# Transformer block: windowed pooling, attention, and a top-four mixture of 32 experts

A Trainium2 kernel in raw Bass, and a series of changes to it. Each change is traced through the code, then its result is given.

The kernel normalizes 512 tokens, mixes them through pooling and attention, adds the projected result to `xs`, and normalizes again into router logits and `h2_rows`. A loop over `njobs` then runs expert jobs of two to four 32-slot chunks, highest chunk first: Pool gathers rows into `xg`, VectorE transposes them into `xT`, TensorE multiplies by the gate and up units in `ring`, VectorE and ScalarE apply a clamped SwiGLU, and TensorE multiplies `aT` by the `w_down` units. Pool scatters `yb` to `y_rows`, while SP refills each weight unit of `ring` once `units_used`, `gu_done` or `dn_done` reports its last read. After the loop the four expert rows of each token are weighted by `gates`, summed into `xs`, and normalized a last time. All order between engines comes from hand-written semaphores; in the loop their chunk counts are read from the table `jobs_i`, and `njobs_i` gives the number of jobs.

## The inputs

The reference program's inputs, by name, type and shape:

~~~text
x: float32 [1, 512, 1024]
norm1_g: float32 [1, 1024]
w_in: float32 [1, 1024, 2560]
pool_w: float32 [1, 4, 64, 64]
pool_scale: float32 [1, 256]
rel_bias: float32 [32, 12]
w_out: float32 [1, 1024, 1024]
norm2_g: float32 [1, 1024]
router_w: float32 [1, 1024, 32]
router_b: float32 [1, 32]
w_gate_up: float32 [1, 32, 1024, 2048]
b_gate_up: float32 [1, 32, 2048]
w_down: float32 [1, 32, 1024, 1024]
b_down: float32 [1, 32, 1024]
final_g: float32 [1024]
~~~

## The kernel

This version passes the check below. Parts that the changes do not touch are left out, as marked.

~~~python
import math
from contextlib import ExitStack
import concourse.bass as bass
import numpy as np
from concourse import mybir
F32 = mybir.dt.float32
F16 = mybir.dt.float16
I32 = mybir.dt.int32
U32 = mybir.dt.uint32
ALU = mybir.AluOpType
ACT = mybir.ActivationFunctionType
AX = mybir.AxisListType
P = 128
D = 1024
S = 512
TT = S // P
KT = D // P
POOL_W = 256
WINDOWS = (2, 4, 8, 16)
PG = POOL_W // 4
HEADS = 12
DH = 64
PAIRS = HEADS // 2
ATT_W = HEADS * DH
BUCKETS = 32
MAX_DIST = 2048
BRANCHES = ((128, 1), (512, 4), (2048, 16))
E = 32
TOPK = 4
FF = 1024
EPS = 1e-5
LIMIT = 7.0
ALPHA = 1.702
MASKED = -1e30
CH = 32
NCH = P // CH
Q = D // 4
UNIT = 2048
RING = 18
SLOTS = 12
MIX_RING = 12
MIXR = KT * S + 64
WORK = 12288
IN_UNITS = 10
OUT_UNITS = 4
PRE = IN_UNITS + OUT_UNITS
JOB_UNITS = 12
FREED = JOB_UNITS - 2
LEAST = 2
AHEAD = NCH - 1
JOBS_MAX = 49
COUNT_MAX = 2 + NCH * JOBS_MAX
FAR = 4096
SKIP = 16384
RLEN = 640
C_ID, C_TRI, C_ONE = 0, 128, 256
C_IOTA = 384
C_TOK = 416
C_CNT = 432
C_INVW = 464
C_SKIPJ = 466
C_PART = 467
C_TOK4 = 468
C_FIRST = 472
C_AFTER = 473
C_END = C_AFTER + 49
ROWS = 5
def bucket_of(dist):
    exact = BUCKETS // 2
    nf = np.maximum(dist, 1).astype(np.float32)
    large = exact + (np.log(nf / np.float32(exact)) / np.float32(math.log(MAX_DIST / exact))
                     * np.float32(BUCKETS - exact)).astype(np.int32)
    return np.where(dist < exact, dist, np.minimum(large, BUCKETS - 1))
# ... lines 74 to 100 left out
def tri(i):
    return i * (i + 1) // 2
def program(nc, x, w_in, w_out, norm1, norm2, final_g, rel_bias, pool_w, pool_scale, router_w,
# ... lines 104 to 106 left out
    bias_by_dist = nc.dram_tensor("bias_by_dist", [HEADS, RLEN], F32).ap()
    h2_rows = nc.dram_tensor("h2_rows", [S * 4, Q], F32).ap()
    y_rows = nc.dram_tensor("y_rows", [S * TOPK * 4, Q], F32).ap()
    with ExitStack() as ctx:
        def sb(name, shape, dt=F32):
            return ctx.enter_context(nc.sbuf_tensor(name, shape, dt))
        def sem(name):
            return ctx.enter_context(nc.semaphore(name))
        bank = [ctx.enter_context(nc.psum_tensor(f"bank{i}", [P, 512], F32)) for i in range(8)]
# ... lines 116 to 168 left out
        jcol = work[:, o + 1280:o + 1296]
        jdiag = work[:, o + 1296:o + 1296 + ROWS * JOBS_MAX]
        jobs_f = sb("jobs_f", [P, ROWS, JOBS_MAX])
        jobs_i = sb("jobs_i", [P, ROWS, JOBS_MAX], I32)
        njobs_i = sb("njobs_i", [P, 1], I32)
        ahead = sb("ahead", [16, 2, 4])
        gu = work[:, 8128:9152].rearrange("p (b n) -> p b n", b=2)
        sg = work[:, 11568:12080].rearrange("p (b n) -> p b n", b=2)
        bt = gain[:, 0:3 * Q]
        act_q = [gain[:, 3 * Q:D], work[:, 9152:9152 + Q]]
        yb = hT[:, 6:8, :].rearrange("p a (c n) -> p (a c) n", c=2)
        final_gain = ring[:, MIX_RING, 0:D]
        hot = work[:, 10240:11264].bitcast(F16).rearrange("p (t n) -> p t n", t=TT)
        slot = work[:, 11264:11520].bitcast(F16)
        pcol = work[:, 11520:11528].bitcast(F16)[:, 0:3 * TT].rearrange("p (t n) -> p t n", t=TT)
        idx_t = work[:, 11536:11544].rearrange("p (c n) -> p c n", c=NCH)
        idx_g = work[:, 11552:11556].bitcast(U32)
        idx_s = work[:, 11560:11564].bitcast(U32)
        xg = hT[:, 0:2, :].rearrange("p a (c n) -> p (a c) n", c=2)
        xT = hT[:, 2:4, :].rearrange("p a (c n) -> p (a c) n", c=2)
        aT = hT[:, 4:6, :].rearrange("p a (c n) -> p (a c) n", c=2)
        cst_in, small_in, gain_in = sem("cst_in"), sem("small_in"), sem("gain_in")
        x_in = [sem(f"x_in{t}") for t in range(TT)]
        mix_full = [sem(f"mix_full{s}") for s in range(MIX_RING)]
        unit_full = [sem(f"unit_full{u}") for u in range(JOB_UNITS)]
        units_used = sem("units_used")
        eps_set, table_in = sem("eps_set"), sem("table_in")
        ssq_done = sem("ssq_done")
# ... lines 197 to 234 left out
        gathered_first, gathered = sem("gathered_first"), sem("gathered")
        x_done = sem("x_done")
        bias_zero, bias_in, bias_spread = sem("bias_zero"), sem("bias_in"), sem("bias_spread")
        gu_done = sem("gu_done")
        gu_read = sem("gu_read")
        gate_clamped, up_clamped = sem("gate_clamped"), sem("up_clamped")
        prod_done, sig_done = sem("prod_done"), sem("sig_done")
        actq_done, act_done = sem("actq_done"), sem("act_done")
        dn_done, y_done = sem("dn_done"), sem("y_done")
        scattered = sem("scattered")
        y_in = [[sem(f"y_in{t}_{a}") for a in range(2)] for t in range(TT)]
        sum_done, fin_done, out_done = sem("sum_done"), sem("fin_done"), sem("out_done")
        pstep = sem("pstep")
        waited_sp, waited_pool, waited_dve = sem("waited_sp"), sem("waited_pool"), sem("waited_dve")
        def mix_slot(n):
            return (n + MIX_RING - IN_UNITS + KT) % MIX_RING
        block = ctx.enter_context(nc.Block())
        @block.sync
        def _(sp):
            for t in range(TT):
                sp.dma_start(xs[:, t, :], xv[t]).then_inc(x_in[t], 16)
                if t == 0:
                    sp.dma_start(cst[:, :], consts).then_inc(cst_in, 16)
            for n in range(PRE):
                if n >= MIX_RING:
                    sp.wait_ge(proj_done, 2 * (n - MIX_RING + 1))
                s = mix_slot(n)
                if n < IN_UNITS:
                    src = w_in[n]
                else:
                    a = (n - IN_UNITS) * 2 * P
                    src = w_out[a:a + 2 * P, :].rearrange("(k p) n -> p k n", p=P)
                dst = ring[:, s, :] if n < IN_UNITS else ring[:, s, :].rearrange("p (k n) -> p k n", k=2)
                sp.dma_start(dst, src).then_inc(mix_full[s], 16)
                if n == 1:
                    for dst, src in ((relb[0:BUCKETS, :], rel_bias), (sel_sb, selector), (rw[:, :, :], router_w),
                                     (rb[:, :], router_b), (pw[:, :, :], pool_w),
                                     (pscale[:, :], pool_scale)):
                        sp.dma_start(dst, src).then_inc(small_in, 16)
            def wait_read(job, u, low):
                if u == KT - 1:
                    sp.wait_ge(gu_done, low + AHEAD)
                elif u == JOB_UNITS - 1:
                    sp.wait_ge(dn_done, low + AHEAD)
                else:
                    sp.wait_ge(units_used, job * FREED + (u + 1 - (u >= KT)))
            def load_unit(e, u):
                if u < KT:
                    src = w_gate_up[bass.ds(e, 1)].rearrange("e (p k) n -> (e k) p n", p=P)[u]
                else:
                    src = w_down[bass.ds(e, 1)].rearrange("e (p u k) n -> (e u) p (k n)", p=P, k=2)[u - KT]
                dst = ring[:, u, :]
                sp.dma_start(dst, src).then_inc(unit_full[u], 16)
            def load_job(e, job, low):
                for u in range(JOB_UNITS):
                    wait_read(job - 1, u, low)
                    sp.sem_inc(waited_sp, 1)
                    sp.wait_ge(unit_full[u], job * 16)
                    sp.sem_inc(waited_sp, 1)
                    load_unit(e, u)
            for n in range(KT):
                sp.wait_ge(proj_done, 2 * (IN_UNITS - KT + n + 1))
                load_unit(0, n)
# ... lines 298 to 309 left out
            sp.sem_inc(waited_sp, 1)
            sp.wait_ge(dn_done, total + AHEAD)
            yv = y_rows.rearrange("(t p r) q -> t p (r q)", t=TT, p=P)
            for t in range(TT):
                for a in range(2):
                    sp.dma_start(ring[:, 3 * t + a, :], yv[t][:, a * UNIT:(a + 1) * UNIT]).then_inc(y_in[t][a], 16)
            for t in range(TT):
                for a in range(2):
                    c = slice(a * D // 2, (a + 1) * D // 2)
                    sp.wait_ge(fin_done, 2 * t + a + 1)
                    sp.dma_start(outv[t][:, c], ring[:, 3 * t + 2, c]).then_inc(out_done, 16)
            sp.wait_ge(out_done, 16 * TT * 2)
        @block.tensor
        def _(pe):
            pe.sem_inc(gu_done, 2 + AHEAD)
            pe.sem_inc(dn_done, 2 + AHEAD)
            pe.wait_ge(cst_in, 16)
            def transposes(src, groups):
                for g in range(2):
                    if groups >= 2:
                        pe.wait_ge(tr_act if g == 0 else tr_dve, groups // 2)
                    for k in range(4):
                        mm = pe.transpose(bank[4 + g][:, k * P:(k + 1) * P],
                                          src[:, (4 * g + k) * P:(4 * g + k + 1) * P], ident)
                    mm.then_inc(tr_done, 1)
# ... lines 335 to 340 left out
            def projection_bank():
                n = groups[0]
                groups[0] += 1
                if n >= 2:
                    pe.wait_ge(proj_act, n - 1)
                return bank[n % 2]
            def project_unit(unit):
                pe.wait_ge(mix_full[mix_slot(unit)], 16)
                for half in range(2):
                    w = ring[:, mix_slot(unit), :].rearrange("p (k n) -> p k n", k=KT)
                    b = projection_bank()
                    for k in range(KT):
                        mm = pe.matmul(b[:, :], w[:, k, half * P:(half + 1) * P], hT[:, k, :],
                                       start=(k == 0), stop=(k == KT - 1))
                        if k == KT - 1:
                            mm.then_inc(proj_done, 1)
                        if k % 4 == 3:
                            yield
            def project_values(unit):
                pe.wait_ge(mix_full[mix_slot(unit)], 16)
                w = ring[:, mix_slot(unit), :].rearrange("p (k n) -> p k n", k=KT)
                for tp in range(2):
                    b = projection_bank()
                    for half in range(2):
                        t = 2 * tp + half
                        for k in range(KT):
                            mm = pe.matmul(b[:, half * 256:(half + 1) * 256], hT[:, k, t * P:(t + 1) * P], w[:, k, :],
                                           start=(k == 0), stop=(k == KT - 1))
                    mm.then_inc(proj_done, 1)
            def scores(pr, i):
                n = TT * pr + i
                if n >= 1:
                    pe.wait_ge(score_read, n)
                else:
                    pe.wait_ge(r_copied, 2)
                for h in range(2):
                    r = slice(h * DH, (h + 1) * DH)
                    mm = pe.matmul(bank[2 + h][:, 0:(i + 1) * P], qk[r, pr % 2, 0, i * P:(i + 1) * P],
                                   qk[r, pr % 2, 1, 0:(i + 1) * P], start=True, stop=True)
                mm.then_inc(score_done, 1)
            def flip(pr, i):
                n = TT * pr + i
                pe.wait_ge(norm_done, 2 * (n + 1))
                if n >= 1:
                    pe.wait_ge(pt_dve, n)
                    pe.wait_ge(pt_act, n)
                for h in range(2):
                    for kb in range(i + 1):
                        a = (tri(i) + kb) * P
                        mm = pe.transpose(bank[4 + h][:, kb * P:(kb + 1) * P], prob[:, h, a:a + P], ident)
                mm.then_inc(pt_done, 1)
            def values(pr, i):
# ... lines 393 to 403 left out
                if i == TT - 1:
                    mm.then_inc(pv_done, 1)
            def project_out(t, n, ks):
                b = bank[2 * (t % 2) + n][:, :]
                for k in ks:
# ... lines 409 to 470 left out
            def flip_h2(t):
                pe.wait_ge(h_done, TT + t + 1)
                transposes(hbuf[:, t % 2, :], 2 * (TT + t))
            def route(t):
                pe.wait_ge(tr_act, TT + t + 1)
                pe.wait_ge(tr_dve, TT + t + 1)
                if t >= 1:
                    pe.wait_ge(lg_copied, t)
                out_ = bank[6][:, t * E:(t + 1) * E]
                for k in range(KT):
                    pe.matmul(out_, hT[:, k, t * P:(t + 1) * P], rw[:, k, :], start=(k == 0), stop=False)
                pe.matmul(out_, ones[0:1, :], rb[:, :], start=False, stop=True).then_inc(lg_done, 1)
# ... lines 483 to 515 left out
            def indices(job):
                pe.wait_ge(hot_done, job + 1)
                for c in range(NCH):
                    for t in range(TT):
                        mm = pe.matmul(bank[7][:, 4 * c:4 * c + 3], hot[:, t, c * P:(c + 1) * P], pcol[:, t, :],
                                       start=(t == 0), stop=(t == TT - 1))
                mm.then_inc(idx_mm, 1)
            indices(0)
            pe.wait_ge(jdiag_done, 1)
            pe.matmul(bank[1][:, 0:ROWS * JOBS_MAX], ones, jdiag, start=True, stop=True).then_inc(jobs_mm, 1)
            pe.wait_ge(jobs_done, 2)
            def run_job(job, chunks, before_job, low):
                def gate_step(c, k):
                    w = ring[:, k, :].rearrange("p (g n) -> p g n", g=2)
                    for j in range(4):
                        mm = pe.matmul(bank[c][j * CH:(j + 1) * CH, :].rearrange("p (g n) -> p g n", g=2),
                                       xT[:, c, k * CH:(k + 1) * CH], w[:, :, j * Q:(j + 1) * Q],
                                       start=(k == 0), stop=(k == KT - 1), tile_position=(0, j * CH))
                    if k == KT - 1:
                        mm.then_inc(gu_done, 1)
                    elif c == 0:
                        mm.then_inc(units_used, 1)
                def gates_together(chunk_list):
                    for k in range(KT // 2):
                        pe.wait_ge(unit_full[k], job * 16 + 16)
                        for c in chunk_list:
                            if k == 0:
                                pe.wait_ge(y_done, before_job + (AHEAD - 1 if c else AHEAD))
                            gate_step(c, k)
                def gate_rest(c):
                    for k in range(KT // 2, KT):
                        if c > 0:
                            pe.wait_ge(unit_full[k], job * 16 + 16)
                        gate_step(c, k)
                def down(c, ks):
                    pe.wait_ge(act_done, low + (AHEAD - c))
                    for k in ks:
                        u = KT + k // 2
                        if c > 0 and k % 2 == 0:
                            pe.wait_ge(unit_full[u], job * 16 + 16)
                        w = ring[:, u, (k % 2) * D:(k % 2 + 1) * D]
                        for j in range(4):
                            mm = pe.matmul(bank[c][j * CH:(j + 1) * CH, 0:Q], aT[:, c, k * CH:(k + 1) * CH],
                                           w[:, j * Q:(j + 1) * Q], start=(k == 0), stop=(k == KT - 1),
                                           tile_position=(0, j * CH))
                        if k == KT - 1:
                            mm.then_inc(dn_done, 1)
                        elif c == 0 and k % 2 == 1:
                            mm.then_inc(units_used, 1)
                every = range(KT)
                indices(job + 1)
                pe.wait_ge(x_done, job + 1)
                with pe.If(chunks > 2):
                    with pe.If(chunks > 3):
                        gates_together((3, 2, 1, 0))
                        gate_rest(3)
                    with pe.Else():
                        gates_together((2, 1, 0))
                    gate_rest(2)
                with pe.Else():
                    gates_together((1, 0))
                gate_rest(1)
                gate_rest(0)
                with pe.If(chunks > 2):
                    with pe.If(chunks > 3):
                        down(3, every)
                    down(2, every)
                down(1, every)
                down(0, every)
            njobs = pe.value_load(njobs_i[0:1, 0:1], min_val=E, max_val=JOBS_MAX - 2)
            with pe.Fori(0, njobs) as job:
                run_job(job, pe.value_load(jobs_i[0:1, 2, bass.ds(job, 1)], min_val=LEAST, max_val=NCH),
                        pe.value_load(jobs_i[0:1, 3, bass.ds(job, 1)], min_val=2, max_val=COUNT_MAX),
                        pe.value_load(jobs_i[0:1, 3, bass.ds(job + 1, 1)], min_val=4, max_val=COUNT_MAX))
        @block.scalar
        def _(act):
            act.sem_inc(sig_done, 2 + AHEAD)
            act.dma_start(gain[:, :], norm1.partition_broadcast(P)).then_inc(gain_in, 16)
            act.wait_ge(eps_set, 1)
            act.activation(st[:, 17:18], eps, ACT.Sqrt).then_inc(table_in, 1)
            def square(src, n):
                act.activation(sq_junk, src, ACT.Square, accum_out=ssq[:, n % TT:n % TT + 1]).then_inc(ssq_done, 1)
            def root(n, k):
                act.activation(rstd[:, n % TT:n % TT + k], ssq[:, n % TT:n % TT + k], ACT.Sqrt,
                               bias=eps, scale=1.0 / D).then_inc(sqrt_done, k)
            for t in range(TT):
                act.wait_ge(x_in[t], 16)
                square(xs[:, t, :], t)
                act.wait_ge(ssq_done, t + 1)
                root(t, 1)
            for t in range(TT):
                act.wait_ge(tr_done, 2 * t + 1)
                act.activation(hT[:, 0:4, t * P:(t + 1) * P], bank[4][:, :].rearrange("p (k s) -> p k s", k=4),
                               ACT.Copy).then_inc(tr_act, 1)
            act.wait_ge(h_done, TT)
            act.dma_start(gain[:, :], norm2.partition_broadcast(P)).then_inc(gain_in, 16)
            copies = [0]
            def copy_group(dst, width, scale=1.0):
                n = copies[0]
                copies[0] += 1
                act.wait_ge(proj_done, n + 1)
                src = bank[n % 2][:, :]
                if width:
                    src = src.rearrange("p (t c) -> p t c", c=width)
                act.activation(dst, src, ACT.Copy, scale=scale).then_inc(proj_act, 1)
            def copy_q(pr):
                copy_group(qk[:, pr % 2, 0, :], 0, DH ** -0.5)
            def copy_k(pr):
                copy_group(qk[:, pr % 2, 1, :], 0)
# ... lines 625 to 632 left out
            for it in range(PAIRS + 1):
# ... lines 634 to 657 left out
                if it >= 1:
                    act.wait_ge(pv_done, it)
                    act.activation(mixT[:, 1 + it, :], bank[6][:, :], ACT.Copy).then_inc(att_out, 1)
            def copy_h2(t):
                act.wait_ge(tr_done, 2 * (TT + t) + 1)
                act.activation(hT[:, 0:4, t * P:(t + 1) * P], bank[4][:, :].rearrange("p (k s) -> p k s", k=4),
                               ACT.Copy).then_inc(tr_act, 1)
            def sum_squares2(t):
                act.wait_ge(x2_done, t + 1)
                act.wait_ge(ssq_done, TT + t)
                square(xs[:, t, :], TT + t)
                act.wait_ge(ssq_done, TT + t + 1)
                root(TT + t, 1)
# ... lines 671 to 678 left out
            act.wait_ge(gate_in, 1)
            act.activation(gates, gates, ACT.Exp).then_inc(gate_exp, 1)
            def load_bias(e):
                act.dma_start(bias_row[0:P:CH, :], biases[bass.ds(e * 4, 4), :])\
                    .then_inc(bias_in, 16)
# ... lines 684 to 687 left out
            with act.Fori(0, njobs) as job:
# ... lines 689 to 691 left out
                def sigmoid(c):
                    act.wait_ge(gate_clamped, low + (AHEAD - c))
                    act.activation(sg[:, c % 2, :], gu[:, c % 2, 0:Q], ACT.Sigmoid, scale=ALPHA)\
                        .then_inc(sig_done, 1)
                act.wait_ge(bias_spread, job + 1)
                load_bias(e)
                with act.If(chunks > 2):
                    with act.If(chunks > 3):
                        sigmoid(3)
                    sigmoid(2)
                sigmoid(1)
                sigmoid(0)
            total = act.value_load(jobs_i[0:1, 3, bass.ds(njobs, 1)], min_val=4, max_val=COUNT_MAX)
            act.wait_ge(bias_in, njobs * 16 + 16)
            act.wait_ge(dn_done, total + AHEAD)
            act.dma_start(final_gain, final_g.partition_broadcast(P)).then_inc(gain_in, 16)
            for t in range(TT):
                act.wait_ge(sum_done, t + 1)
                act.wait_ge(ssq_done, 2 * TT + t)
                square(xs[:, t, :], 2 * TT + t)
                act.wait_ge(ssq_done, 2 * TT + t + 1)
                root(2 * TT + t, 1)
        @block.gpsimd
        def _(pool):
            steps = [0]
            def link(ins):
                ins.then_inc(pstep, 1)
                steps[0] += 1
                pool.wait_ge(pstep, steps[0])
# ... lines 721 to 729 left out
            def load_table(pr):
                src = bass.AP(bias_by_dist.tensor, 2 * pr * RLEN, [[1, P], [RLEN, 2], [1, S]])
                pool.dma_start(btab[:, pr % 2, :, :], src).then_inc(bt_in[pr % 2], 16)
            load_table(0)
            load_table(1)
# ... lines 735 to 750 left out
            for pr in range(PAIRS):
                for i in range(TT):
# ... lines 753 to 755 left out
                    for h in range(2):
                        pv = prob[:, h, a:a + (i + 1) * P]
                        pool.tensor_scalar(pv, pv, row_inv[:, h:h + 1], None, ALU.mult).then_inc(norm_done, 1)
                if pr + 2 < PAIRS:
                    pool.wait_ge(score_read, TT * (pr + 1))
# ... lines 761 to 768 left out
            def gather(c, done):
                pool.indirect_dma_start(xg[:, c, :], None, h2_rows,
                                        bass.IndirectOffsetOnAxis(ap=idx_g[:, c:c + 1], axis=0),
                                        bounds_check=last_token, oob_is_err=False).then_inc(done, 16)
            pool.wait_ge(lg_done, TT)
            pool.wait_ge(tr_done, 4 * TT)
            pool.memset(xg, 0.0).then_inc(xg_zero, 1)
            pool.wait_ge(xg_zero, 1)
            pool.wait_ge(idx_done, 1)
# ... lines 778 to 781 left out
            with pool.Fori(0, njobs) as job:
# ... lines 783 to 785 left out
                def scatter(c):
                    pool.wait_ge(y_done, low + (AHEAD - c))
                    pool.sem_inc(waited_pool, 1)
                    pool.indirect_dma_start(y_rows, bass.IndirectOffsetOnAxis(ap=idx_s[:, c:c + 1], axis=0),
                                            yb[:, c, :], None, bounds_check=last_row, oob_is_err=False)\
                        .then_inc(scattered, 16)
# ... lines 792 to 805 left out
                scatter(0)
            pool.wait_ge(gathered, pool.value_load(jobs_i[0:1, 4, bass.ds(njobs, 1)], min_val=32,
                                                   max_val=16 * COUNT_MAX))
        @block.vector
        def _(dve):
            steps = [0]
            def link(ins):
                ins.then_inc(step, 1)
                steps[0] += 1
                dve.wait_ge(step, steps[0])
# ... lines 816 to 819 left out
            def norm(t, phase):
                if t >= 2 or phase:
                    dve.wait_ge(tr_done, 2 * (phase * TT + t - 1))
                if phase and t >= 2:
                    dve.wait_ge(h2_out[t % 2], 16 * (t // 2))
                dve.scalar_tensor_tensor(hbuf[:, t % 2, :], xs[:, t, :], rstd[:, t:t + 1], gain[:, :],
                                         ALU.mult, ALU.mult).then_inc(h_done, 1)
            def copy_h(t, phase):
                dve.wait_ge(tr_done, 2 * (phase * TT + t + 1))
                dve.tensor_copy(hT[:, 4:8, t * P:(t + 1) * P], bank[5][:, :].rearrange("p (k s) -> p k s", k=4))\
                    .then_inc(tr_dve, 1)
# ... lines 831 to 842 left out
            def invert(n):
                dve.wait_ge(exp_done, 2 * (n + 1))
                if n:
                    dve.wait_ge(norm_done, 2 * n)
                dve.reciprocal(row_inv, row_sum).then_inc(inv_done, 1)
            for it in range(PAIRS + 1):
                for i in range(TT):
# ... lines 850 to 857 left out
                    if it < PAIRS:
# ... lines 859 to 862 left out
                        for h in range(2):
                            ins = dve.tensor_tensor_reduce(prob[:, h, a:a + (i + 1) * P], bank[2 + h][:, 0:(i + 1) * P],
                                                           btab[:, it % 2, h, 0:(i + 1) * P][:, ::-1], 1.0, -3e38,
                                                           ALU.add, ALU.max, row_max[:, h:h + 1])
                        ins.then_inc(score_read, 1)
                        dve.wait_ge(score_read, n + 1)
                        dve.tensor_scalar(neg_max, row_max, -1.0, None, ALU.mult).then_inc(negmax_done, 1)
            iota = cst[:, C_IOTA:C_IOTA + E]
            tok = cst[:, C_TOK:C_TOK + TT * TOPK].rearrange("p (t k) -> p t k", t=TT)
# ... lines 872 to 878 left out
            def residual(t):
                dve.wait_ge(op_done, t + 1)
                for n in range(2):
                    part = xs[:, t, n * 512:(n + 1) * 512]
                    ins = dve.tensor_tensor(part, bank[2 * (t % 2) + n][:, :], part, ALU.add)
                    if n == 1:
                        ins.then_inc(x2_done, 1)
            def norm2(t):
                dve.wait_ge(sqrt_done, TT + t + 1)
                link(dve.reciprocal(rstd[:, t:t + 1], rstd[:, t:t + 1]))
                if t == 0:
                    dve.wait_ge(gain_in, 32)
                norm(t, 1)
            def choose(t):
# ... lines 893 to 902 left out
                with nc.allow_low_precision(reason="sums of one 1 at the most"):
                    dve.tensor_reduce(mask[:, t, :], by_expert, AX.X, ALU.add).then_inc(mask_done, 1)
                dve.wait_ge(mask_done, t + 1)
                link(dve.tensor_tensor(chose[:, t], chose[:, t], tok[:, t, :].unsqueeze(2).broadcast_to(shape),
                                       ALU.mult))
                link(dve.tensor_reduce(pos4[:, t, :], by_expert, AX.X, ALU.add))
            def job_columns(e, n, wait):
                wait(dve.tensor_scalar(job_r, rank[:, :, bass.ds(e, 1)].rearrange("p t e -> p (t e)"),
                                       jobs_f[:, 1, bass.ds(n, 1)] if n is not None else 0.0, float(FAR),
                                       ALU.subtract, ALU.add))
                dve.tensor_copy(pcol[:, :, 1], pos4[:, :, bass.ds(e, 1)].rearrange("p t e -> p (t e)"))
                for t in range(TT):
                    ins = dve.tensor_scalar(hot[:, t, :], slot, job_r[:, t:t + 1], None, ALU.is_equal)
                ins.then_inc(hot_done, 1)
            def job_rows(n, wait):
                dve.wait_ge(idx_mm, n + 1)
                rows = bank[7][:, 0:4 * NCH].rearrange("p (c n) -> p c n", c=NCH)
                wait(dve.tensor_copy(job_p.unsqueeze(2), rows[:, :, 2:3]))
                wait(dve.scalar_tensor_tensor(idx_t, job_p.unsqueeze(2).broadcast_to([P, NCH, 2]), float(-SKIP),
                                              rows[:, :, 0:2],
                                              ALU.mult, ALU.add))
                dve.tensor_scalar(idx_g, idx_t[:, :, 0], cst[:, C_SKIPJ:C_SKIPJ + 1], None, ALU.add)\
                    .then_inc(idx_done, 1)
# ... lines 926 to 968 left out
            before_j, after_j = tri_c[:, 0:JOBS_MAX], cst[:, C_AFTER:C_AFTER + JOBS_MAX]
            for n, (sums, col) in enumerate(((ident[:, 0:JOBS_MAX], 0), (ident[:, 0:JOBS_MAX], 3),
                                             (ident[:, 0:JOBS_MAX], 5), (before_j, 5), (after_j, 5))):
                ins = dve.tensor_scalar(jdiag[:, n * JOBS_MAX:(n + 1) * JOBS_MAX], sums,
                                        jcol[:, col:col + 1], None, ALU.mult)
            ins.then_inc(jdiag_done, 1)
            dve.wait_ge(jobs_mm, 1)
            table = bank[1][:, 0:ROWS * JOBS_MAX].rearrange("p (r n) -> p r n", r=ROWS)
            link(dve.tensor_copy(jobs_f[:, :, :], table))
            link(dve.tensor_scalar(jobs_f[:, 3, :], jobs_f[:, 3, :], 2.0, None, ALU.add))
            dve.tensor_copy(njobs_i[:, :], blk_end[:, E - 1:E]).then_inc(jobs_done, 1)
            dve.tensor_copy(jobs_i[:, :, :], jobs_f[:, :, :]).then_inc(jobs_done, 1)
            gv = gates.rearrange("p (t k) -> p t k", t=TT)
            dve.tensor_tensor(gv, top[:, :, 0:TOPK], top[:, :, 0:1].broadcast_to([P, TT, TOPK]), ALU.subtract)\
                .then_inc(gate_in, 1)
            def flip_x(c, last):
                ins = dve.transpose(xT[:, c, :], xg[:, c, :].rearrange("p (i k) -> p k i", k=KT))
                if last:
                    ins.then_inc(x_done, 1)
            dve.wait_ge(gathered_first, 16 * NCH)
            for c in range(NCH):
                flip_x(c, c == NCH - 1)
            job_columns(1, None, link)
            link(dve.tensor_copy(keep_s, idx_t[:, :, 1]))
            njobs = dve.value_load(njobs_i[0:1, 0:1], min_val=E, max_val=JOBS_MAX - 2)
            base = steps[0]
            with dve.Fori(0, njobs) as job:
                inner = [0]
                def link_job(ins):
                    ins.then_inc(step, 1)
                    inner[0] += 1
                    dve.wait_ge(step, job * STEPS + (base + inner[0]))
                chunks = dve.value_load(jobs_i[0:1, 2, bass.ds(job, 1)], min_val=LEAST, max_val=NCH)
                next_chunks = dve.value_load(jobs_i[0:1, 2, bass.ds(job + 1, 1)], min_val=LEAST, max_val=NCH)
                before_job = dve.value_load(jobs_i[0:1, 3, bass.ds(job, 1)], min_val=2, max_val=COUNT_MAX)
                low = dve.value_load(jobs_i[0:1, 3, bass.ds(job + 1, 1)], min_val=4, max_val=COUNT_MAX)
                rows_in = dve.value_load(jobs_i[0:1, 4, bass.ds(job + 1, 1)], min_val=32, max_val=16 * COUNT_MAX)
                after = dve.value_load(jobs_i[0:1, 0, bass.ds(job + 2, 1)], min_val=0, max_val=E - 1)
                def swiglu(c):
                    b = c % 2
                    gate, up = gu[:, b, 0:Q], gu[:, b, Q:2 * Q]
                    dve.wait_ge(gu_done, low + (AHEAD - c))
                    dve.tensor_tensor(gu[:, b, :], bank[c][:, :], bt[:, 0:2 * Q], ALU.add).then_inc(gu_read, 1)
                    dve.wait_ge(gu_read, low + (AHEAD - c))
                    dve.tensor_scalar(gate, gate, LIMIT, None, ALU.min).then_inc(gate_clamped, 1)
                    dve.tensor_scalar(up, up, LIMIT, -LIMIT, ALU.min, ALU.max).then_inc(up_clamped, 1)
                    dve.wait_ge(gate_clamped, low + (AHEAD - c))
                    dve.wait_ge(up_clamped, low + (AHEAD - c))
                    dve.scalar_tensor_tensor(up, up, 1.0, gate, ALU.add, ALU.mult).then_inc(prod_done, 1)
                    dve.wait_ge(prod_done, low + (AHEAD - c))
                    dve.wait_ge(sig_done, low + (AHEAD - c))
                    dve.tensor_tensor(act_q[b], up, sg[:, b, :], ALU.mult).then_inc(actq_done, 1)
                    dve.wait_ge(actq_done, low + (AHEAD - c))
                    dve.transpose(aT[:, c, :], act_q[b].rearrange("p (i k) -> p k i", k=KT)).then_inc(act_done, 1)
                def add_bias(c):
                    dve.wait_ge(dn_done, low + (AHEAD - c))
                    dve.tensor_tensor(yb[:, c, :], bank[c][:, 0:Q], bt[:, 2 * Q:3 * Q], ALU.add).then_inc(y_done, 1)
                dve.wait_ge(y_done, before_job + AHEAD)
                dve.wait_ge(bias_in, job * 16 + 16)
                dve.sem_inc(waited_dve, 1)
                dve.stream_shuffle(bt, bias_row[:, :], [0] * CH).then_inc(bias_spread, 1)
                job_rows(job + 1, link_job)
                dve.wait_ge(bias_spread, job + 1)
                dve.sem_inc(waited_dve, 1)
                with dve.If(chunks > 2):
                    with dve.If(chunks > 3):
                        swiglu(3)
                    swiglu(2)
# ... lines 1037 to 1046 left out
                job_columns(after, job + 2, link_job)
                dve.wait_ge(scattered, before_job * 16)
                link_job(dve.tensor_scalar(idx_s, keep_s, cst[:, C_SKIPJ:C_SKIPJ + 1], None, ALU.add))
                link_job(dve.tensor_copy(keep_s, idx_t[:, :, 1]))
                dve.sem_inc(waited_dve, 1)
                with dve.If(chunks > 2):
                    with dve.If(chunks > 3):
                        add_bias(3)
                    add_bias(2)
                add_bias(1)
                add_bias(0)
                assert inner[0] == STEPS
            dve.wait_ge(gate_exp, 1)
            total = [0]
            def link_end(ins):
                ins.then_inc(step, 1)
                total[0] += 1
                dve.wait_ge(step, njobs * STEPS + (base + total[0]))
            link_end(dve.tensor_reduce(gsum, gv, AX.X, ALU.add))
            link_end(dve.reciprocal(ginv, gsum))
            link_end(dve.tensor_tensor(gv, gv, ginv.unsqueeze(2).broadcast_to([P, TT, TOPK]), ALU.mult))
            dve.wait_ge(gain_in, 48)
            def add_experts(t):
                rows = ring[:, 3 * t:3 * t + 2, :].rearrange("p a (k d) -> p (a k) d", k=2)
                for k in range(TOPK):
                    if k % 2 == 0:
                        dve.wait_ge(y_in[t][k // 2], 16)
                    ins = dve.scalar_tensor_tensor(xs[:, t, :], rows[:, k, :], gv[:, t, k:k + 1], xs[:, t, :],
                                                   ALU.mult, ALU.add)
                    if k < TOPK - 1:
                        link_end(ins)
                ins.then_inc(sum_done, 1)
            def final_norm(t):
                dve.wait_ge(sqrt_done, 2 * TT + t + 1)
                link_end(dve.reciprocal(rstd[:, t:t + 1], rstd[:, t:t + 1]))
                for a in range(2):
                    c = slice(a * D // 2, (a + 1) * D // 2)
                    dve.scalar_tensor_tensor(ring[:, 3 * t + 2, c], xs[:, t, c], rstd[:, t:t + 1], final_gain[:, c],
                                             ALU.mult, ALU.mult).then_inc(fin_done, 1)
            for t in range(TT):
                add_experts(t)
                if t >= 1:
                    final_norm(t - 1)
            final_norm(TT - 1)
STEPS = 5
def kernel(x, norm1_g, w_in, pool_w, pool_scale, rel_bias, w_out, norm2_g, router_w, router_b,
           w_gate_up, b_gate_up, w_down, b_down, final_g):
    import concourse.bacc as bacc
    from concourse.bass_utils import run_bass_kernel_spmd
    def a(t):
        return np.ascontiguousarray(np.asarray(t))
# ... lines 1098 to 1118 left out
    for name, t in ins.items():
        t = np.ascontiguousarray(t)
        arrays[f"in_{name}"] = t
        args.append(nc.dram_tensor(f"in_{name}", t.shape, mybir.dt.from_np(t.dtype), kind="ExternalInput").ap())
    out = nc.dram_tensor("out_0", (S, D), F32, kind="ExternalOutput").ap()
# ... lines 1124 to 1127 left out
~~~

## The check

Each version is built for the chip and then run in the instruction-level simulator with its race detector on. The run must end, and the outputs must be finite and agree with the reference within bounds. A version can fail by a data race (a PSUM bank conflict among them), a semaphore race, a deadlock, NaN or inf, wrong values, a read of memory that it has not written, or a refusal by the build. The simulator fills memory that was never written with NaN and refuses most reads of bytes that still belong to an earlier tile.

## Change 1, to the kernel above

~~~diff
--- before.py
+++ after.py
@@ -280,9 +280,9 @@
                     sp.wait_ge(units_used, job * FREED + (u + 1 - (u >= KT)))
             def load_unit(e, u):
                 if u < KT:
-                    src = w_gate_up[bass.ds(e, 1)].rearrange("e (p k) n -> (e k) p n", p=P)[u]
+                    src = w_gate_up[bass.ds(e, 1)].rearrange("e (j k i) n -> (e k) j i n", j=4, i=CH)[u]
                 else:
-                    src = w_down[bass.ds(e, 1)].rearrange("e (p u k) n -> (e u) p (k n)", p=P, k=2)[u - KT]
+                    src = w_down[bass.ds(e, 1)].rearrange("e (j u i k) n -> (e u) j i (k n)", j=4, k=2, i=CH)[u - KT]
                 dst = ring[:, u, :]
                 sp.dma_start(dst, src).then_inc(unit_full[u], 16)
             def load_job(e, job, low):
@@ -525,28 +525,21 @@
             pe.matmul(bank[1][:, 0:ROWS * JOBS_MAX], ones, jdiag, start=True, stop=True).then_inc(jobs_mm, 1)
             pe.wait_ge(jobs_done, 2)
             def run_job(job, chunks, before_job, low):
-                def gate_step(c, k):
-                    w = ring[:, k, :].rearrange("p (g n) -> p g n", g=2)
-                    for j in range(4):
-                        mm = pe.matmul(bank[c][j * CH:(j + 1) * CH, :].rearrange("p (g n) -> p g n", g=2),
-                                       xT[:, c, k * CH:(k + 1) * CH], w[:, :, j * Q:(j + 1) * Q],
-                                       start=(k == 0), stop=(k == KT - 1), tile_position=(0, j * CH))
-                    if k == KT - 1:
-                        mm.then_inc(gu_done, 1)
-                    elif c == 0:
-                        mm.then_inc(units_used, 1)
-                def gates_together(chunk_list):
-                    for k in range(KT // 2):
-                        pe.wait_ge(unit_full[k], job * 16 + 16)
-                        for c in chunk_list:
-                            if k == 0:
-                                pe.wait_ge(y_done, before_job + (AHEAD - 1 if c else AHEAD))
-                            gate_step(c, k)
-                def gate_rest(c):
-                    for k in range(KT // 2, KT):
+                def gate(c, ks):
+                    if 0 in ks:
+                        pe.wait_ge(y_done, before_job + (AHEAD - 1 if c else AHEAD))
+                    for k in ks:
                         if c > 0:
                             pe.wait_ge(unit_full[k], job * 16 + 16)
-                        gate_step(c, k)
+                        w = ring[:, k, :].rearrange("p (g n) -> p g n", g=2)
+                        for j in range(4):
+                            mm = pe.matmul(bank[c][j * CH:(j + 1) * CH, :].rearrange("p (g n) -> p g n", g=2),
+                                           xT[:, c, k * CH:(k + 1) * CH], w[:, :, j * Q:(j + 1) * Q],
+                                           start=(k == 0), stop=(k == KT - 1), tile_position=(0, j * CH))
+                        if k == KT - 1:
+                            mm.then_inc(gu_done, 1)
+                        elif c == 0:
+                            mm.then_inc(units_used, 1)
                 def down(c, ks):
                     pe.wait_ge(act_done, low + (AHEAD - c))
                     for k in ks:
@@ -567,15 +560,10 @@
                 pe.wait_ge(x_done, job + 1)
                 with pe.If(chunks > 2):
                     with pe.If(chunks > 3):
-                        gates_together((3, 2, 1, 0))
-                        gate_rest(3)
-                    with pe.Else():
-                        gates_together((2, 1, 0))
-                    gate_rest(2)
-                with pe.Else():
-                    gates_together((1, 0))
-                gate_rest(1)
-                gate_rest(0)
+                        gate(3, every)
+                    gate(2, every)
+                gate(1, every)
+                gate(0, every)
                 with pe.If(chunks > 2):
                     with pe.If(chunks > 3):
                         down(3, every)
@@ -982,7 +970,7 @@
             dve.tensor_tensor(gv, top[:, :, 0:TOPK], top[:, :, 0:1].broadcast_to([P, TT, TOPK]), ALU.subtract)\
                 .then_inc(gate_in, 1)
             def flip_x(c, last):
-                ins = dve.transpose(xT[:, c, :], xg[:, c, :].rearrange("p (i k) -> p k i", k=KT))
+                ins = dve.transpose(xT[:, c, :], xg[:, c, :])
                 if last:
                     ins.then_inc(x_done, 1)
             dve.wait_ge(gathered_first, 16 * NCH)
~~~

The change issues gate matmuls one chunk at a time, regroups the rows `load_unit` reads from `w_gate_up` and `w_down`, and drops the rearrangement in `flip_x`. Two things are to be checked: whether `xT` and the `w_gate_up` units in `ring` hold the same contraction index on each partition at each step, and whether `aT` and the `w_down` units do so too.

`flip_x` now passes `xg[:, c, :]` as it lies. By the Trainium skill's page on VectorE, its transpose works on 32×32 blocks, so block k moves column 32k + i of partition block j to partition 32j + i. Block j of `xg` carries quarter j of a token's row, so step k holds contraction index 256j + 32k + i. The pattern `"e (j k i) n -> (e k) j i n"` puts row 256j + 32k + i of `w_gate_up` on that partition of unit k. These two agree at all eight steps.

The transpose into `aT` still reads `act_q[b].rearrange("p (i k) -> p k i", k=KT)`, so partition 32j + i at step k holds activation 256j + 8i + k. `w_down` is now loaded by `"e (j u i k) n -> (e u) j i (k n)"`, and `down` reads unit `KT + k // 2`, half `k % 2`. The weight row there is 256j + 64(k // 2) + 2i + k % 2. On partition 1 at step 0, activation 8 meets row 2. Every semaphore still counts correctly, so the run ends with expert outputs that sum mismatched products.

Verdict: it gives wrong values.

Result: the version gave wrong values.

~~~text
output 0 (1, 512, 1024): relative error 5.483e-01 (under 2e-2 is asked for); farthest at (0, 126, 276): 1.1718804836273193 for -1.6466283798217773
~~~

## Change 2, to the kernel above

~~~diff
--- before.py
+++ after.py
@@ -525,28 +525,21 @@
             pe.matmul(bank[1][:, 0:ROWS * JOBS_MAX], ones, jdiag, start=True, stop=True).then_inc(jobs_mm, 1)
             pe.wait_ge(jobs_done, 2)
             def run_job(job, chunks, before_job, low):
-                def gate_step(c, k):
-                    w = ring[:, k, :].rearrange("p (g n) -> p g n", g=2)
-                    for j in range(4):
-                        mm = pe.matmul(bank[c][j * CH:(j + 1) * CH, :].rearrange("p (g n) -> p g n", g=2),
-                                       xT[:, c, k * CH:(k + 1) * CH], w[:, :, j * Q:(j + 1) * Q],
-                                       start=(k == 0), stop=(k == KT - 1), tile_position=(0, j * CH))
-                    if k == KT - 1:
-                        mm.then_inc(gu_done, 1)
-                    elif c == 0:
-                        mm.then_inc(units_used, 1)
-                def gates_together(chunk_list):
-                    for k in range(KT // 2):
-                        pe.wait_ge(unit_full[k], job * 16 + 16)
-                        for c in chunk_list:
-                            if k == 0:
-                                pe.wait_ge(y_done, before_job + (AHEAD - 1 if c else AHEAD))
-                            gate_step(c, k)
-                def gate_rest(c):
-                    for k in range(KT // 2, KT):
+                def gate(c, ks):
+                    if 0 in ks:
+                        pe.wait_ge(y_done, before_job + (AHEAD - 1 if c else AHEAD))
+                    for k in ks:
                         if c > 0:
                             pe.wait_ge(unit_full[k], job * 16 + 16)
-                        gate_step(c, k)
+                        w = ring[:, k, :].rearrange("p (g n) -> p g n", g=2)
+                        for j in range(4):
+                            mm = pe.matmul(bank[c][j * CH:(j + 1) * CH, :].rearrange("p (g n) -> p g n", g=2),
+                                           xT[:, c, k * CH:(k + 1) * CH], w[:, :, j * Q:(j + 1) * Q],
+                                           start=(k == 0), stop=(k == KT - 1), tile_position=(0, j * CH))
+                        if k == KT - 1:
+                            mm.then_inc(gu_done, 1)
+                        elif c == 0:
+                            mm.then_inc(units_used, 1)
                 def down(c, ks):
                     pe.wait_ge(act_done, low + (AHEAD - c))
                     for k in ks:
@@ -567,15 +560,10 @@
                 pe.wait_ge(x_done, job + 1)
                 with pe.If(chunks > 2):
                     with pe.If(chunks > 3):
-                        gates_together((3, 2, 1, 0))
-                        gate_rest(3)
-                    with pe.Else():
-                        gates_together((2, 1, 0))
-                    gate_rest(2)
-                with pe.Else():
-                    gates_together((1, 0))
-                gate_rest(1)
-                gate_rest(0)
+                        gate(3, every)
+                    gate(2, every)
+                gate(1, every)
+                gate(0, every)
                 with pe.If(chunks > 2):
                     with pe.If(chunks > 3):
                         down(3, every)
~~~

The change replaces `gates_together` and `gate_rest` with one `gate` function that runs all `KT` steps of a chunk before the next chunk starts. Two things are to be checked: whether every unit that `gate(0, every)` reads is covered by an earlier wait on `unit_full`, and whether each increment of `units_used` and `gu_done` still follows the last read of the unit that `wait_read` frees.

`run_job` always calls `gate(1, every)` and then `gate(0, every)`. For c > 0 every step executes `pe.wait_ge(unit_full[k], job * 16 + 16)`, so `gate(1, every)` alone waits for all eight units, k = 0 to 7. `gate(0, every)` has no such wait, but it stands behind those eight on the same queue. All its reads are covered.

`wait_read` frees unit u ≤ 6 at `units_used` ≥ `job * FREED` + u + 1. A job adds seven counts in `gate(0, every)` and three in `down(0, every)`, at k = 1, 3 and 5, which makes `FREED` = 10. Chunk 0 runs last, and the count sits on the fourth matmul of its step. The Trainium skill's page on TensorE says matmuls complete in program order, so every chunk has finished with unit k by then.

Unit 7 is freed by `gu_done`, which starts at `2 + AHEAD` and gains one per chunk. With `low` equal to 2 plus the chunks through this job, `low + AHEAD` is chunk 0's own increment at step 7, the last read of that unit.

Verdict: it passes the check.

Result: the version passed the check.

## Change 3, on top of change 2

~~~diff
--- before.py
+++ after.py
@@ -280,9 +280,9 @@
                     sp.wait_ge(units_used, job * FREED + (u + 1 - (u >= KT)))
             def load_unit(e, u):
                 if u < KT:
-                    src = w_gate_up[bass.ds(e, 1)].rearrange("e (p k) n -> (e k) p n", p=P)[u]
+                    src = w_gate_up[bass.ds(e, 1)].rearrange("e (j k i) n -> (e k) j i n", j=4, i=CH)[u]
                 else:
-                    src = w_down[bass.ds(e, 1)].rearrange("e (p u k) n -> (e u) p (k n)", p=P, k=2)[u - KT]
+                    src = w_down[bass.ds(e, 1)].rearrange("e (j u i k) n -> (e u) j i (k n)", j=4, k=2, i=CH)[u - KT]
                 dst = ring[:, u, :]
                 sp.dma_start(dst, src).then_inc(unit_full[u], 16)
             def load_job(e, job, low):
@@ -970,7 +970,7 @@
             dve.tensor_tensor(gv, top[:, :, 0:TOPK], top[:, :, 0:1].broadcast_to([P, TT, TOPK]), ALU.subtract)\
                 .then_inc(gate_in, 1)
             def flip_x(c, last):
-                ins = dve.transpose(xT[:, c, :], xg[:, c, :].rearrange("p (i k) -> p k i", k=KT))
+                ins = dve.transpose(xT[:, c, :], xg[:, c, :])
                 if last:
                     ins.then_inc(x_done, 1)
             dve.wait_ge(gathered_first, 16 * NCH)
@@ -1007,7 +1007,7 @@
                     dve.wait_ge(sig_done, low + (AHEAD - c))
                     dve.tensor_tensor(act_q[b], up, sg[:, b, :], ALU.mult).then_inc(actq_done, 1)
                     dve.wait_ge(actq_done, low + (AHEAD - c))
-                    dve.transpose(aT[:, c, :], act_q[b].rearrange("p (i k) -> p k i", k=KT)).then_inc(act_done, 1)
+                    dve.transpose(aT[:, c, :], act_q[b].rearrange("p (u i k) -> p u k i", k=2, i=CH)).then_inc(act_done, 1)
                 def add_bias(c):
                     dve.wait_ge(dn_done, low + (AHEAD - c))
                     dve.tensor_tensor(yb[:, c, :], bank[c][:, 0:Q], bt[:, 2 * Q:3 * Q], ALU.add).then_inc(y_done, 1)
~~~

The change regroups the weight rows that `load_unit` puts on each partition and alters the input patterns of the transposes into `xT` and `aT`. Two things are to be checked: whether `aT` and the `w_down` units hold the same contraction index on each partition at each step, and whether `xT` and the `w_gate_up` units do so too.

The transpose into `aT` reads `"p (u i k) -> p u k i"` with k = 2 and i = 32, so its 32-column block number 2u + k takes columns 64u + 2i + k. VectorE transposes each 32×32 block inside its own partition block j, so partition 32j + i at step 2u + k holds activation 256j + 64u + 2i + k. The new `w_down` pattern `"e (j u i k) n -> (e u) j i (k n)"` puts row 256j + 64u + 2i + k on partition 32j + i, in half k of unit `KT` + u. `down` reads exactly unit `KT + k // 2`, half `k % 2`, so the indices match at all eight steps.

`flip_x` now takes `xg[:, c, :]` directly, so block k takes columns 32k + i. Partition 32j + i of `xT` at step k holds hidden index 256j + 32k + i. `"e (j k i) n -> (e k) j i n"` stores row 256j + 32k + i there in unit k, and `gate` reads `ring[:, k, :]`. Both contractions visit each of 1024 indices once, only in a different order, and every destination keeps its size and semaphore.

Verdict: it passes the check.

Result: the version passed the check.

## Change 4, on top of change 3

~~~diff
--- before.py
+++ after.py
@@ -970,7 +970,7 @@
             dve.tensor_tensor(gv, top[:, :, 0:TOPK], top[:, :, 0:1].broadcast_to([P, TT, TOPK]), ALU.subtract)\
                 .then_inc(gate_in, 1)
             def flip_x(c, last):
-                ins = dve.transpose(xT[:, c, :], xg[:, c, :])
+                ins = dve.transpose(xT[:, c, :], xg[:, c, :].rearrange("p (i k) -> p k i", k=KT))
                 if last:
                     ins.then_inc(x_done, 1)
             dve.wait_ge(gathered_first, 16 * NCH)
~~~

The change makes `flip_x` transpose `xg` through the `p (i k) -> p k i` rearrangement and leaves `load_unit` and the transpose into `aT` as they are. Two things are to be checked: whether `aT` and the `w_down` units hold the same contraction index on each partition at each step, and whether `xT` and the `w_gate_up` units do so too.

The transpose into `aT` reads `"p (u i k) -> p u k i"` with k = 2 and i = 32, so partition 32j + i at step 2u + k holds activation 256j + 64u + 2i + k. `load_unit` reads `w_down` by `"e (j u i k) n -> (e u) j i (k n)"`, which places row 256j + 64u + 2i + k on that partition, in half k of unit `KT` + u. `down` reads unit `KT + k // 2`, half `k % 2`, so this pair agrees.

`flip_x` now reads `xg` through `"p (i k) -> p k i"` with k = `KT` = 8. VectorE transposes 32×32 blocks, so block k takes columns 8i + k, and partition 32j + i of `xT` at step k holds hidden index 256j + 8i + k. `load_unit` still uses `"e (j k i) n -> (e k) j i n"`, so unit k holds row 256j + 32k + i on that partition. On partition 1 at step 0, hidden index 8 is multiplied by row 1.

Both sides have the expected shapes and each semaphore keeps its count, so nothing stops the run. The gate and up sums in `bank[c]` mix unlike indices, and the expert outputs carry wrong values.

Verdict: it gives wrong values.

Result: the version gave wrong values.

~~~text
output 0 (1, 512, 1024): relative error 5.509e-01 (under 2e-2 is asked for); farthest at (0, 88, 718): 1.6813404560089111 for -1.2247657775878906
~~~
